# A change to a kernel

A Trainium2 kernel in Tile. Each change is traced through the code before it is run; then its result is given, and at the end why.

## The inputs

From the reference program:

~~~python
D_MODEL = 2048
BATCH = 1
SEQ = 512
DEPTH = 1
GRID_W = 64
CTX_LEN = 256
D_MIX = D_MODEL
D_S5 = D_MIX // 2
D_CONV = D_MIX - D_S5
S5_GROUP = 16
S5_GROUPS = D_S5 // S5_GROUP
S5_STATE = 64
N_DIR = 2
CONV_WIDTH = 3
D_IN = 2 * D_S5 + 4 * D_CONV
DEEPNORM_ALPHA = (2.0 * DEPTH) ** 0.25
DEEPNORM_BETA = (8.0 * DEPTH) ** -0.25
LN_EPS = 1e-6
DT_MIN = 1e-3
DT_MAX = 1e-1
kernel_name = 'hybrid_s5_shortconv_deepnorm_dit'
_drawn_inputs = setup_inputs
def setup_inputs(seed: int = 0) -> dict:
    key = jax.random.key(seed)
    ks = jax.random.split(key, 24)
    f32 = jnp.float32
    def nrm(k, shape, s):
        return s * jax.random.normal(k, shape, f32)
    s5_a = (DEPTH, N_DIR, S5_GROUPS, S5_STATE)
    s5_b = (DEPTH, N_DIR, S5_GROUPS, S5_STATE, S5_GROUP)
    s5_c = (DEPTH, N_DIR, S5_GROUPS, S5_GROUP, S5_STATE)
    n_idx = jnp.arange(S5_STATE, dtype=f32)
    return {
        'x': nrm(ks[0], (BATCH, SEQ, D_MODEL), 1.0),
        'c': nrm(ks[1], (BATCH, D_MODEL), 1.0),
        'ctx': nrm(ks[2], (BATCH, CTX_LEN, D_MODEL), 1.0),
        'c_ctx': nrm(ks[3], (D_MODEL,), 1.0),
        'w_ada': nrm(ks[4], (DEPTH, D_MODEL, 3 * D_MODEL), 0.5 * D_MODEL ** -0.5),
        'b_ada': nrm(ks[5], (DEPTH, 3 * D_MODEL), 0.02),
        'w_in': nrm(ks[6], (DEPTH, D_MODEL, D_IN), D_MODEL ** -0.5),
        's5_a_re': -0.5 + nrm(ks[7], s5_a, 0.01),
        's5_a_im': math.pi * n_idx + nrm(ks[8], s5_a, 0.01),
        's5_log_dt': jax.random.uniform(ks[9], (DEPTH, N_DIR, S5_GROUPS), f32,
                                        math.log(DT_MIN), math.log(DT_MAX)),
        's5_b_re': nrm(ks[10], s5_b, (2 * S5_GROUP) ** -0.5),
        's5_b_im': nrm(ks[11], s5_b, (2 * S5_GROUP) ** -0.5),
        's5_c_re': nrm(ks[12], s5_c, S5_STATE ** -0.5),
        's5_c_im': nrm(ks[13], s5_c, S5_STATE ** -0.5),
        's5_d': nrm(ks[14], (DEPTH, D_S5), 1.0),
        'w_glu': nrm(ks[15], (DEPTH, D_S5, D_S5), D_S5 ** -0.5),
        'b_glu': nrm(ks[16], (DEPTH, D_S5), 0.02),
        'conv_w': nrm(ks[17], (DEPTH, CONV_WIDTH, D_CONV), CONV_WIDTH ** -0.5),
        'conv_b': nrm(ks[18], (DEPTH, D_CONV), 0.02),
        'w_out': nrm(ks[19], (DEPTH, D_MIX, D_MODEL), DEEPNORM_BETA * D_MIX ** -0.5),
        'ln_g': 1.0 + nrm(ks[20], (DEPTH, D_MODEL), 0.02),
        'ln_b': nrm(ks[21], (DEPTH, D_MODEL), 0.02),
    }
def setup_inputs(seed=0):
    import zlib
    import numpy as np
    out = dict(_drawn_inputs(seed))
    spreads = {}
    factors = {'ctx': 64.0,
     'c_ctx': 64.0,
     'b_ada': 6.986,
     's5_a_re': 64.0,
     's5_a_im': 64.0,
     's5_log_dt': 64.0,
     's5_b_re': 64.0,
     's5_b_im': 64.0,
     's5_c_re': 64.0,
     's5_c_im': 64.0,
     'w_glu': 6.407,
     'b_glu': 64.0,
     'conv_b': 32.255,
     'ln_g': 8.265,
     'ln_b': 7.949}
    for name, (base, spread) in spreads.items():
        noise = np.random.default_rng([zlib.crc32(name.encode()), seed]).standard_normal(out[name].shape)
        drawn = base * np.exp(spread * noise) if base else spread * noise
        out[name] = __import__('jax').numpy.asarray(drawn.astype(out[name].dtype))
    for name, factor in factors.items():
        out[name] = (out[name] * factor).astype(out[name].dtype)
    return out
~~~

## The kernel

This version passes the check below. Parts that the changes do not touch are left out, as marked.

~~~python
import math
from contextlib import ExitStack
import concourse.bass as bass
import concourse.tile as tile
from concourse import mybir
from concourse._compat import with_exitstack
F32 = mybir.dt.float32
F32R = mybir.dt.float32r
I32 = mybir.dt.int32
AF = mybir.ActivationFunctionType
OP = mybir.AluOpType
P = 128
D = 2048
KT = 16
SEQ = 512
CTX = 256
L = 8
NCH = 64
NCX = 32
NU = NCH + NCX
NG = 64
H = 16
ALPHA = 2.0 ** 0.25
EPS = 1e-6
MAGIC = 12582912.0
class _Clock:
    def __init__(self):
        self.t = {"pe": 0.0, "dve": 0.0, "act": 0.0, "pool": 0.0, "sp": 0.0}
        self.hw = self.floor = self.bw = 0.0
        self.last = None
        self.wr, self.rd, self.who = {}, {}, {}
    @staticmethod
    def key(x):
        return getattr(x, "tensor", x).name
    def ready(self, *xs):
        return max(self.wr.get(self.key(x), 0.0) for x in xs)
    def free(self, x):
        k = self.key(x)
        return max(self.wr.get(k, 0.0), self.rd.get(k, 0.0))
class _Pool:
    def __init__(self, cm, clock):
        self._cm, self._c, self._rings, self._all = cm, clock, {}, []
    def __enter__(self):
        self._p = self._cm.__enter__()
        self._floor = self._c.floor
        return self
    def __exit__(self, *a):
        if a[0] is None:
            self._c.floor = max([self._c.floor] + [self._c.free(t) for t in self._all])
        return self._cm.__exit__(*a)
    def tile(self, shape, dt, name, tag=None, bufs=1):
        t = self._p.tile(shape, dt, name=name, tag=tag or name, bufs=bufs)
        ring = self._rings.setdefault(tag or name, [])
        ring.append(t)
        self._all.append(t)
        self._c.rd[self._c.key(t)] = self._c.free(ring.pop(0)) if len(ring) > bufs else self._floor
        return t
class _Timed:
    def __init__(self, engine, name, clock):
        self._e, self._n, self._c = engine, name, clock
# ... lines 61 to 77 left out
    def __getattr__(self, what):
        f = getattr(self._e, what)
        def call(*a, **k):
# ... lines 81 to 97 left out
            else:
                if e == "dve" and any(c.key(x) == c.last for x in ins):
                    start += 0.12
                end = start + self.cost(what, a)
# ... lines 102 to 119 left out
):
# ... lines 121 to 123 left out
    ve, ac = _Timed(nc.vector, "dve", clk), _Timed(nc.scalar, "act", clk)
    pe, gp, sp = _Timed(nc.tensor, "pe", clk), _Timed(nc.gpsimd, "pool", clk), _Timed(nc.sync, "sp", clk)
    def pool(**k):
        return _Pool(tc.tile_pool(**k), clk)
    base = ctx.enter_context(pool(name="base", bufs=1))
    dram = ctx.enter_context(tc.tile_pool(name="dram", bufs=1, space=bass.MemoryType.DRAM))
# ... lines 130 to 132 left out
    def spill(nm, shape):
        return [dram.tile(shape, F32, name=f"{nm}{i}") for i in range(8)]
# ... lines 135 to 139 left out
    def slot(name, dt=F32):
        return base.tile([P, SEQ], dt, name=name, tag="hk", bufs=32)
    def cslot(name, dt=F32):
        return hcp.tile([P, CTX], dt, name=name, tag="hc", bufs=32)
    ident = base.tile([P, P], F32, name="ident")
    ones = base.tile([P, P], F32, name="ones")
    cs = base.tile([P, KT, 32], F32, name="cs")
    ss = base.tile([P, KT, 2, 2], F32, name="ss")
    bss = base.tile([P, KT, 2], F32, name="bss")
    cvw = base.tile([P, 8, 3], F32, name="cvw")
    cvb = base.tile([P, 8], F32, name="cvb")
    bgl = base.tile([P, 8], F32, name="bgl")
    def tt(out, a, b, op, e=None):
        (e or ve).tensor_tensor(out, a, b, op=op)
    LA, SA = 7, 2
    raws, his = {}, {}
    items = []
    def pair():
        return [base.tile([P, 512], F32R, name=nm, tag=nm, bufs=3) for nm in ("whi", "wlo")]
    def add(src, consume, alloc=pair):
        items.append((src, consume, alloc))
    st = {"load": 0, "split": 0, "pos": 0}
    def load():
        j = st["load"]
        r = base.tile([P, 512], F32, name="raw", tag="raw", bufs=5)
        sp.dma_start(r, items[j][0])
        raws[j] = r
        st["load"] += 1
    def ahead(i):
        while st["load"] < min(i + LA + 1, len(items)) or st["split"] < min(i + SA + 1, len(items)):
            if st["split"] < min(i + SA + 1, st["load"]):
                j = st["split"]
                hi, lo = items[j][2]()
                r = raws.pop(j)
                ac.activation(hi, r, AF.Copy)
                tt(lo, r, hi.bitcast(F32), OP.subtract)
                his[j] = (hi, lo)
                st["split"] += 1
            else:
                load()
    gens, pend = [], []
    def later(t, fn):
        pend.append((t + 0.5, fn))
    def bg(slack=2.0):
        while True:
# ... lines 185 to 190 left out
            for g in list(gens):
                if ck["dve"] >= ck["pe"] + slack:
                    return
                try:
                    if next(g) != "stall":
                        moved = True
                        break
# ... lines 198 to 203 left out
    def until(cond):
        while not cond():
            yield "stall"
    def drain():
        while gens or pend:
            ck["pe"] += 0.5
            bg()
    def need(cond):
        while not cond():
            ck["pe"] += 0.5
            bg()
    def run_items(upto, idle=False):
        while st["pos"] < upto and (gens or pend or not idle):
            i = st["pos"]
            ahead(i)
            items[i][1](*his.pop(i))
            st["pos"] += 1
            bg()
    PW = prm.tile([P, 2, L, NG], F32, name="PW")
    MW = prm.tile([P, 2, 2, NG], F32, name="MW")
    MC = prm.tile([P, 2, 2, NG], F32, name="MC")
    MT = [prm.tile([P, 2, 2, NG], F32, name=f"MT{i}") for i in range(5)]
    dsk = prm.tile([P, 8, 2], F32, name="dsk")
    lam = prm.tile([P, 3, NG], F32, name="lam")
    eye16 = prm.tile([P, H], F32, name="eye16")
    def make_m(m, z):
        ve.tensor_copy(m[:, 0, 0], z[:, 0])
        ve.tensor_copy(m[:, 0, 1], z[:, 0])
        ve.tensor_copy(m[:, 1, 0], z[:, 1])
        ve.tensor_scalar(m[:, 1, 1], z[:, 1], -1.0, None, op0=OP.mult)
    def bc(ap, n):
        return ap.unsqueeze(1).to_broadcast([ap.shape[0], n] + list(ap.shape[1:]))
    def cmul(o, m, z, tmp):
        tt(tmp, m, bc(z, 2), OP.mult)
        tt(o, tmp[:, 0], tmp[:, 1, ::-1], OP.add)
    def s5_params(hp):
        ve.tensor_copy(eye16, ident[:, 0:H])
        for j in range(1, 4):
            tt(eye16, eye16, ident[:, 32 * j:32 * j + H], OP.add)
        are, aim, ldt = lam[:, 0], lam[:, 1], lam[:, 2]
        n = 0
        def tmp():
            nonlocal n
            n += 1
            return hp.tile([P, NG], F32, name=f"pt{n}", tag="pt", bufs=22)
        def ts(o, a, s1, s2, o1, o2=None):
            if o2 is None:
                ve.tensor_scalar(o, a, s1, None, op0=o1)
            else:
                ve.tensor_scalar(o, a, s1, s2, op0=o1, op1=o2)
        def stt(o, a, s, b, o1, o2):
            ve.scalar_tensor_tensor(o, a, s, b, op0=o1, op1=o2)
        def rnd(o, a, mul, off):
            ts(o, a, mul, off, OP.mult, OP.add)
            ts(o, o, MAGIC, None, OP.add)
            ts(o, o, MAGIC, None, OP.subtract)
        def exp(o, v):
            xc, k, r, y, m = tmp(), tmp(), tmp(), tmp(), tmp()
            ki = hp.tile([P, NG], I32, name=f"ki{n}", tag="ki", bufs=2)
            ts(xc, v, -87.0, 88.0, OP.max, OP.min)
            rnd(k, xc, 1.44269504088896341, 0.0)
            yield 0
            stt(r, k, -0.693359375, xc, OP.mult, OP.add)
            stt(r, k, 2.12194440e-4, r, OP.mult, OP.add)
            ts(y, r, 1.9875691500e-4, None, OP.mult)
            for cf in (1.3981999507e-3, 8.3334519073e-3, 4.1665795894e-2, 1.6666665459e-1, 0.5, 1.0):
                stt(y, y, cf, r, OP.add, OP.mult)
                yield 0
            ts(y, y, 1.0, None, OP.add)
            ts(k, k, 127.0, 8388608.0, OP.add, OP.mult)
            ve.tensor_copy(ki, k)
            tt(y, y, ki.bitcast(F32), OP.mult)
            ts(m, v, -87.0, None, OP.is_ge)
            tt(o, y, m, OP.mult)
        yield from until(lambda: st["pos"] > 18)
        dt, e, th = tmp(), tmp(), tmp()
        yield from exp(dt, ldt)
        yield 0
        tt(th, are, dt, OP.mult)
        yield from exp(e, th)
        yield 0
        tt(th, aim, dt, OP.mult)
        k, r, z, s, c = tmp(), tmp(), tmp(), tmp(), tmp()
        rnd(k, th, 0.636619772367581343, 0.0)
        stt(r, k, -1.5703125, th, OP.mult, OP.add)
        stt(r, k, -4.837512969970703125e-4, r, OP.mult, OP.add)
        stt(r, k, -7.54978995489188e-8, r, OP.mult, OP.add)
        tt(z, r, r, OP.mult)
        ts(s, z, -1.9515295891e-4, 8.3321608736e-3, OP.mult, OP.add)
        tt(s, s, z, OP.mult)
        stt(s, s, -1.6666654611e-1, z, OP.add, OP.mult)
        tt(s, s, r, OP.mult)
        tt(s, s, r, OP.add)
        ts(c, z, 2.443315711809948e-5, -1.388731625493765e-3, OP.mult, OP.add)
        tt(c, c, z, OP.mult)
        stt(c, c, 4.166664568298827e-2, z, OP.add, OP.mult)
        stt(c, c, -0.5, z, OP.add, OP.mult)
        ts(c, c, 1.0, None, OP.add)
        yield 0
        k2, k4, m1, m2, m3, sn, cn = (tmp() for _ in range(7))
        rnd(k2, k, 0.5, -0.25)
        stt(m1, k2, -2.0, k, OP.mult, OP.add)
        rnd(k4, k2, 0.5, -0.25)
        stt(m2, k4, -2.0, k2, OP.mult, OP.add)
        tt(m3, m1, m2, OP.mult)
        stt(m3, m3, -2.0, m1, OP.mult, OP.add)
        tt(m3, m3, m2, OP.add)
        ts(m2, m2, -2.0, 1.0, OP.mult, OP.add)
        ts(m3, m3, -2.0, 1.0, OP.mult, OP.add)
        ts(k2, m1, -1.0, 1.0, OP.mult, OP.add)
        tt(sn, s, k2, OP.mult)
        tt(k4, c, m1, OP.mult)
        tt(sn, sn, k4, OP.add)
        tt(cn, c, k2, OP.mult)
        tt(k4, s, m1, OP.mult)
        tt(cn, cn, k4, OP.add)
        tt(sn, sn, m2, OP.mult)
        tt(cn, cn, m3, OP.mult)
        yield 0
        pw = [hp.tile([P, 2, NG], F32, name=f"pw{i}", tag="pw", bufs=3) for i in range(3)]
        t4 = hp.tile([P, 2, 2, NG], F32, name="pt4")
        a1 = hp.tile([P, 2, NG], F32, name="a1")
        cf = hp.tile([P, 2, NG], F32, name="cf")
        tt(a1[:, 0], e, cn, OP.mult)
        tt(a1[:, 1], e, sn, OP.mult)
        M1 = hp.tile([P, 2, 2, NG], F32, name="M1")
        make_m(M1, a1)
        nr, dn, u1, u2 = tmp(), tmp(), tmp(), tmp()
        ts(nr, a1[:, 0], -1.0, None, OP.add)
        tt(dn, are, are, OP.mult)
        tt(u1, aim, aim, OP.mult)
        tt(dn, dn, u1, OP.add)
        ve.reciprocal(dn, dn)
        tt(u1, nr, are, OP.mult)
        tt(u2, a1[:, 1], aim, OP.mult)
        tt(u1, u1, u2, OP.add)
        tt(cf[:, 0], u1, dn, OP.mult)
        tt(u1, a1[:, 1], are, OP.mult)
        tt(u2, nr, aim, OP.mult)
        tt(u1, u1, u2, OP.subtract)
        tt(cf[:, 1], u1, dn, OP.mult)
        make_m(MC, cf)
        yield 0
        cmul(pw[2], M1, cf, t4)
        make_m(MW, pw[2])
        yield 0
        cur = pw[0]
        ve.memset(cur[:, 0], 1.0)
        ve.memset(cur[:, 1], 0.0)
        for i in range(8):
            gp.tensor_copy(PW[0:64, :, 7 - i, :], cur[0:64])
            gp.tensor_copy(PW[64:128, :, i, :], cur[64:128])
            if i == 0:
                cur = a1
            else:
                nx = pw[1 + i % 2]
                cmul(nx, M1, cur, t4)
                cur = nx
            yield 0
        for i in range(5):
            make_m(MT[i], cur)
            if i < 4:
                nx = pw[1 + i % 2]
                cmul(nx, MT[i], cur, t4)
                cur = nx
            yield 0
    def head():
        with pool(name="head", bufs=1) as hp, \
                pool(name="hps", bufs=1, space=bass.MemoryType.PSUM) as ps:
            c2 = hp.tile([P, KT, 2], F32, name="c2")
            sp.dma_start(c2, c2_in)
            jp = hp.tile([P, P], I32, name="jp")
            gp.iota(jp, pattern=[[1, P]], base=0, channel_multiplier=-1)
            ve.tensor_scalar(ident, jp, 0.0, None, op0=OP.is_equal)
            gp.memset(ones, 1.0)
            gp.memset(cs, 0.0)
            ac.activation(cs[:, :, 0:2], c2, AF.Silu)
            xt = {}
            def load_x(q):
                t = hp.tile([P, D], F32, name="xt", tag="wa", bufs=7)
                if q == 0:
                    for f in range(4):
                        sp.dma_start(t[:, f * 512:(f + 1) * 512], x_in[0:P, f * 512:(f + 1) * 512])
                    xt[q] = t
                    return
                sp.dma_start(t, x_in[q * P:(q + 1) * P] if q < 4 else ctx_in[(q - 4) * P:(q - 3) * P])
                xt[q] = t
            def load_ada(k, hf):
                t = hp.tile([P, D], F32, name="wa", tag="wa", bufs=7)
                (ac if k + hf == 0 else gp).dma_start(t, wada_ss[k, hf])
                return t.rearrange("p (k c) -> p k c", k=8)
            epst = hp.tile([P, 1], F32, name="epst")
            ve.memset(epst, EPS)
            ev = 0
            order = [(k, hf) for k in range(KT) for hf in range(2)]
            wa = {}
            nload = 0
            def ada_ahead(n):
                nonlocal nload
                while nload < min(n, len(order)):
                    wa[order[nload]] = load_ada(*order[nload])
                    nload += 1
            for q in range(6):
                load_x(q)
            acc = [ps.tile([P, 512], F32, name=f"acc{i}") for i in range(6)]
            aps = ps.tile([P, 512], F32, name="aps")
            cps = ps.tile([P, 512], F32, name="cps")
            for k in range(KT):
                if k < 14:
                    xl[k], xc[k] = slot("xl"), cslot("xc")
                else:
                    xl[k] = hp.tile([P, SEQ], F32, name=f"xl{k}")
                    xc[k] = hp.tile([P, CTX], F32, name=f"xc{k}")
            sts, rss = {}, {}
            def stats(q):
                stt = hp.tile([P, 4, 6], F32, name="bst", tag="bst", bufs=2)
                mv = hp.tile([P, 2], F32, name="mv", tag="mv", bufs=3)
                for f in range(4):
                    ve.bn_stats(stt[:, f], xt[q][:, f * 512:(f + 1) * 512])
                    yield
                ve.bn_aggr(mv, stt)
                sts[q] = mv
                rss[q] = rstd_a(hp, mv[:, 1:2], epst)
                yield
            def norm(q):
                t = xt[q]
                yield from rstd_b(rss[q], sts[q][:, 1:2])
                ve.tensor_scalar(t, t, sts[q][:, 0:1], rss[q][:, 3:4], op0=OP.subtract, op1=OP.mult)
            def turn(q):
                t = xt[q]
                for k4 in range(4):
                    b = acc[(4 * q + k4) % 6]
                    for k in range(4):
                        kk = k4 * 4 + k
                        pe.transpose(b[:, k * P:(k + 1) * P], t[:, kk * P:(kk + 1) * P], ident)
                    for k in range(4):
                        kk = k4 * 4 + k
                        dst = xl[kk][:, q * P:(q + 1) * P] if q < 4 else xc[kk][:, (q - 4) * P:(q - 3) * P]
                        ac.activation(dst, b[:, k * P:(k + 1) * P], AF.Copy)
            def ada(k, hf):
                w = wa.pop((k, hf))
                for j in range(8):
                    pe.matmul(aps[32 * (j % 4):32 * (j % 4) + 32, 0:256], cs[:, hf * 8 + j], w[:, j],
                              start=hf == 0 and j < 4, stop=hf == 1 and j > 3)
                ada_ahead(2 * k + hf + 8)
            def do_k(k, whi, wlo, ms):
                lh, ll, ch, cl = hhi[k], hlo[k], chi[k], clo[k]
                for m in ms:
                    wh, wl = whi[:, m * P:(m + 1) * P], wlo[:, m * P:(m + 1) * P]
                    la = acc[m]
                    ca = acc[4 + m // 2][:, (m % 2) * 256:(m % 2) * 256 + 256]
                    for n_, (w, a, b) in enumerate(((wh, lh, ch), (wh, ll, cl), (wl, lh, ch))):
                        first, last = k == 0 and n_ == 0, k == KT - 1 and n_ == 2
                        pe.matmul(la, w, a, start=first, stop=last)
                        pe.matmul(ca, w, b, start=first and m % 2 == 0, stop=last and m % 2 == 1,
                                  skip_group_check=True)
            hbox["do_k"] = do_k
            def combine(k):
                part = hp.tile([P, 256], F32, name="part", tag="part", bufs=2)
                ac.activation(part, aps[:, 0:256], AF.Copy)
                yield
                for f in range(2):
                    pe.transpose(cps[:, f * P:(f + 1) * P], part[:, f * P:(f + 1) * P], ident)
                s = ss[:, k]
                p4 = cps[:, 0:256].rearrange("p (f j m) -> p f m j", f=2, j=4)[:, :, 0:2]
                ve.tensor_reduce(s, p4, op=OP.add, axis=mybir.AxisListType.X)
                tt(s, s, bss[:, k].unsqueeze(2).to_broadcast([P, 2, 2]), OP.add)
                ve.tensor_scalar(s[:, 1], s[:, 1], 1.0, None, op0=OP.add)
                yield
            def modulate(k):
                hhi[k], hlo[k] = slot("hhi", F32R), slot("hlo", F32R)
                chi[k], clo[k] = cslot("chi", F32R), cslot("clo", F32R)
                for m, x, hi, lo in ((0, xl, hhi, hlo), (1, xc, chi, clo)):
                    sh, sc = ss[:, k, 0, m:m + 1], ss[:, k, 1, m:m + 1]
                    ac.activation(hi[k], x[k], AF.Identity, scale=sc, bias=sh)
                    ve.tensor_scalar(x[k], x[k], sc, sh, op0=OP.mult, op1=OP.add)
                    tt(lo[k], x[k], hi[k].bitcast(F32), OP.subtract)
            for _ in stats(0):
                pass
            ada_ahead(1)
            for q in range(6):
                todo = [norm(q)] + ([stats(q + 1)] if q < 5 else [])
                if q == 0:
                    for _ in todo.pop(0):
                        pass
                while todo:
                    for g in list(todo):
                        try:
                            next(g)
                        except StopIteration:
                            todo.remove(g)
                if q == 0:
                    ada_ahead(4)
                    sp.dma_start(bss, b_ss)
                    sp.dma_start(cvw, cv_w)
                    sp.dma_start(cvb, cv_b)
                    sp.dma_start(bgl, b_glu)
                    sp.dma_start(lam, lam_in)
                    sp.dma_start(dsk, dsk_in)
                if q == 5:
                    ada(0, 0)
                    ada(0, 1)
                    c = combine(0)
                    next(c)
                turn(q)
                if q == 2:
                    for _ in range(4):
                        load()
            halves = [(k, ms) for k in range(KT) for ms in ((0, 1), (2, 3))]
            pos = 0
            def half():
                nonlocal pos
                k, ms = halves[pos]
                ahead(k)
                do_k(k, *his[k], ms)
                pos += 1
                if ms[0] == 2:
                    his.pop(k)
                    st["pos"] += 1
                bg()
            for k in range(KT):
                if k > 0:
                    ada(k, 0)
                    if k > 1:
                        half()
                    ada(k, 1)
                    c = combine(k)
                    next(c)
                if k > 1:
                    half()
                if k == 0:
                    ahead(0)
                next(c)
                modulate(k)
            while pos < len(halves):
                half()
            drain()
            for m in range(4):
                put_u(m, acc[m], acc[4 + m // 2][:, (m % 2) * 256:(m % 2) * 256 + 256],
                      hp.tile([P, D], F32, name="ut", tag="wa", bufs=7))
    def rstd_a(pool, var, epst):
        sd = pool.tile([P, 4], F32, name="sd", tag="sd", bufs=3)
        ac.activation(sd[:, 0:1], var, AF.Sqrt, bias=epst)
        return sd
    def rstd_b(sd, var):
        ve.reciprocal(sd[:, 1:2], sd[:, 0:1])
        yield
        ve.tensor_scalar(sd[:, 2:3], var, EPS, sd[:, 1:2], op0=OP.add, op1=OP.mult)
        yield
        tt(sd[:, 2:3], sd[:, 2:3], sd[:, 1:2], OP.mult)
        yield
        ve.tensor_scalar(sd[:, 2:3], sd[:, 2:3], -0.5, 1.5, op0=OP.mult, op1=OP.add)
        yield
        tt(sd[:, 3:4], sd[:, 2:3], sd[:, 1:2], OP.mult)
        yield
    def put_u(m, lat, cx, t):
        t = t[:, :L * NU].rearrange("p (s c) -> p s c", s=L)
        ac.activation(t[:, :, 0:NCH], lat.rearrange("p (s c) -> p s c", s=L), AF.Copy)
        ve.tensor_copy(t[:, :, NCH:NU], cx.rearrange("p (s c) -> p s c", s=L))
        ac.dma_start(Ud[m].rearrange("s p c -> p s c"), t)
    hbox, OB = {}, {}
    for k in range(KT):
        add(w_u[k], None)
    for m in range(4, 8):
        box = {}
        for pc in range(4):
            def f(whi, wlo, m=m, pc=pc, box=box):
                if pc == 0:
                    box["l"], box["c"] = bank(), bank()
                mm3(box["l"], whi, wlo, pc * 4, 4, hhi, hlo, KT)
                mm3(box["c"][:, :CTX], whi, wlo, pc * 4, 4, chi, clo, KT)
                if pc == 3:
                    put_u(m, box["l"], box["c"][:, :CTX], cvp.tile([P, L * NU], F32, name="ut", tag="cvs"))
            add(w_m[m - 4, pc], f)
    def conv_items(i, idx):
        box = {}
        def fin(w, ps):
            if w == 0:
                v = cvp.tile([P, 512], F32, name="cvv", tag="cvv", bufs=2)
                ac.activation(v, ps, AF.Copy)
                box["v"] = v
            elif w == 1:
                s = cvp.tile([P, L * NU], F32, name="cvs", tag="cvs")[:, 0:640].rearrange("p (b c) -> p b c", c=NCH)
                box["s"] = s
                tt(s[:, 1:9], ps.rearrange("p (s c) -> p s c", s=L), box["v"].rearrange("p (s c) -> p s c", s=L), OP.mult)
                b0 = s[:, 0].rearrange("p (r c) -> p r c", c=8)
                b9 = s[:, 9].rearrange("p (r c) -> p r c", c=8)
                b1 = s[:, 1].rearrange("p (r c) -> p r c", c=8)
                b8 = s[:, 8].rearrange("p (r c) -> p r c", c=8)
                gp.memset(b0[:, :, 0:1], 0.0)
                gp.memset(b9[:, :, 7:8], 0.0)
                gp.tensor_copy(b0[:, :, 1:8], b8[:, :, 0:7])
                gp.tensor_copy(b9[:, :, 0:7], b1[:, :, 1:8])
                cv = cvp.tile([P, 512], F32, name="cvt", tag="cvt", bufs=2)
                box["cv"] = cv
                c3 = cv.rearrange("p (s c) -> p s c", s=L)
                ac.activation(c3, s[:, 1:9], AF.Identity, scale=cvw[:, i, 1:2], bias=cvb[:, i:i + 1])
                ve.scalar_tensor_tensor(c3, s[:, 0:8], cvw[:, i, 0:1], c3, op0=OP.mult, op1=OP.add)
                ve.scalar_tensor_tensor(c3, s[:, 2:10], cvw[:, i, 2:3], c3, op0=OP.mult, op1=OP.add)
            elif w == 2:
                tt(box["cv"], ps, box["cv"], OP.mult)
            else:
                z = cvp.tile([P, 512], F32, name="cvv", tag="cvv", bufs=2)
                ac.activation(z, ps, AF.Silu)
                cv = box["cv"]
                tt(cv, cv, z, OP.mult)
                later(clk.ready(cv), lambda: sp.dma_start(Od[i], cv))
        for w in range(4):
            for pc in range(4):
                def f(whi, wlo, w=w, pc=pc):
                    if pc == 0:
                        box["p"] = bank()
                    mm3(box["p"], whi, wlo, pc * 4, 4, hhi, hlo, KT)
                    if pc == 3:
                        fin(w, box["p"])
                add(w_m[idx + w, pc], f)
    for i in range(8):
        conv_items(i, 4 + 4 * i)
    box_z, box_g = {}, {}
    def z_items(m):
        for pc in range(4):
            def f(whi, wlo, pc=pc):
                if pc == 0:
                    box_z[m] = bank()
                mm3(box_z[m], whi, wlo, pc * 4, 4, hhi, hlo, KT)
                if pc == 3:
                    z = cvp.tile([P, 512], F32, name="cvv", tag="cvv", bufs=2)
                    ac.activation(z, box_z[m], AF.Silu)
                    later(clk.ready(z), lambda: sp.dma_start(Zd[m], z))
            add(w_m[36 + m, pc], f)
    def glu_items(m):
        for pc in range(2):
            def f(whi, wlo, pc=pc):
                if pc == 0:
                    box_g[m] = bank()
                    if m == 0:
                        need(lambda: 7 in OB["Glo"])
                    for n in ((0, 1) if m == 0 else (m + 1,) if m < 7 else ()):
                        OB["load_z"](n)
                    OB["load_oc"](m)
                mm3(box_g[m], whi, wlo, pc * 4, 4, OB["Ghi"], OB["Glo"], 8)
                if pc == 1:
                    sg = cvp.tile([P, 512], F32, name="cvt", tag="cvt", bufs=2)
                    ac.activation(sg, box_g[m], AF.Sigmoid, bias=bgl[:, m:m + 1])
                    t = cvp.tile([P, 512], F32, name="cvv", tag="cvv", bufs=2)
                    tt(t, OB["Ghi"][m].bitcast(F32), OB["Glo"][m].bitcast(F32), OP.add)
                    tt(t, t, sg, OP.mult)
                    tt(t, t, OB["zs"].pop(m), OP.mult)
                    ac.activation(OB["OSh"][m], t, AF.Copy)
                    tt(OB["OSl"][m], t, OB["OSh"][m].bitcast(F32), OP.subtract)
            add(w_glu[m, pc], f)
    for m in range(8):
        if m == 7:
            n_conv_a = len(items)
        z_items(m)
    for m in range(8):
        glu_items(m)
    n_in = len(items)
    kept, waiting = {}, set()
    def out_piece(k, b, q, box, whi, wlo):
        oh, ol = (OB["OSh"][k], OB["OSl"][k]) if k < 8 else (OB["OCh"][k - 8], OB["OCl"][k - 8])
        if k == 0:
            box[q] = bank(("mm", "bg")[b % 2])
        c = slice(q * P, (q + 1) * P)
        pe.matmul(box[q], oh[:, c], whi, start=k == 0, stop=False, skip_group_check=True)
        pe.matmul(box[q], oh[:, c], wlo, start=False, stop=False, skip_group_check=True)
        pe.matmul(box[q], ol[:, c], whi, start=False, stop=k == KT - 1, skip_group_check=True)
    for b in range(4):
        box = {}
        for k in range(KT):
            def f(whi, wlo, k=k, b=b, qs=range(4 if b < 3 else 2), box=box):
                if b == 3:
                    kept[k] = (whi, wlo)
                for q in qs:
                    out_piece(k, b, q, box, whi, wlo)
                if b == 0 and k < 8:
                    OB["oc_split"](k)
                if b < 3 and k % 2:
                    n = 8 * b + k // 2
                    OB["load_r"](n) if n < 16 else OB["load_ln"](n - 16)
                if k == KT - 1:
                    need(lambda: b in OB["gate_done"])
                    for q in qs:
                        waiting.add((q, b))
                        gens.append(OB['epi'](q, b, box[q]))
                        if b == 3:
                            gens.append(OB['final'](q))
            add(w_out[b, k], f, pair if b < 3 else lambda k=k: OB["keep"](k))
    head()
    cvp = ctx.enter_context(pool(name="cvp", bufs=1))
    mps = ctx.enter_context(pool(name="mps", bufs=1, space=bass.MemoryType.PSUM, reuse_waits="tile"))
    def mm3(o, whi, wlo, k0, nk, hi, lo, kt):
        for j in range(nk):
            k = k0 + j
            wh, wl = whi[:, j * P:(j + 1) * P], wlo[:, j * P:(j + 1) * P]
            for n_, (w, a) in enumerate(((wh, hi), (wh, lo), (wl, hi))):
                pe.matmul(o, w, a[k], start=k == 0 and n_ == 0, stop=k == kt - 1 and n_ == 2, skip_group_check=True)
    def bank(tag="mm", bufs=4):
        return mps.tile([P, 512], F32, name=tag, tag=tag, bufs=bufs)
    pp_cm = pool(name="pp", bufs=1, side="right")
    pp = pp_cm.__enter__()
    gens.append(s5_params(pp))
    run_items(32)
    drain()
    pp_cm.__exit__(None, None, None)
    hc_cm.__exit__(None, None, None)
    v_cm = pool(name="vst", bufs=1, side="right")
    V = v_cm.__enter__().tile([P, 65, 2, NG], F32, name="vst")
    s5_cm = pool(name="s5", bufs=1, side="right")
    s5 = s5_cm.__enter__()
    def flat(name, tag, n, bufs=1, size=None):
        return s5.tile([P, size or n], F32, name=name, tag=tag, bufs=bufs)[:, :n]
    def b_bar(i, raw, mul):
        t4 = flat("bt4", "t2", 512, size=1024).rearrange("p (w r g h) -> p w r g h", w=2, r=2, g=8)
        b4 = s5.tile([P, 2, 8, H], F32, name="bb", tag="bb")
        cmul4(b4, mul, raw, t4, i)
        return b4
    def cmul4(o, m, z, t4, i):
        for w in range(2):
            tt(t4[:, w], m[:, w, :, 8 * i:8 * i + 8].unsqueeze(3).to_broadcast([P, 2, 8, H]), z, OP.mult)
        tt(o, t4[:, 0], t4[:, 1, ::-1], OP.add)
    def load_uu(i):
        u = s5.tile([P, 8, NU], F32, name="uu", tag="uu", bufs=2)
        gp.dma_start(u, Ud[i].rearrange("s (h g) c -> (s h) g c", g=8))
        return u
    def load_par(src, i, nm):
        t = s5.tile([P] + list(src.shape[2:]), F32, name=nm, tag=nm, bufs=2 if nm == "cr" else 1)
        gp.dma_start(t, src[:, i])
        return t
    def outer(pw, i, terms, o, t1, op):
        def pz(r, z):
            a = pw[:, r, :, 8 * i:8 * i + 8].rearrange("p s g -> p g s").unsqueeze(3).to_broadcast([P, 8, L, H])
            return a, z.unsqueeze(2).to_broadcast([P, 8, L, H])
        tt(o, *pz(*terms[0]), OP.mult)
        yield 0
        tt(t1, *pz(*terms[1]), OP.mult)
        yield 0
        tt(o, o, t1, op)
        yield 0
    def tab(nm, tag):
        return flat(nm, tag, 1024).rearrange("p (g s h) -> p g s h", g=8, s=L)
    t_done, w_done, k_done, y_done, g_done = set(), set(), set(), set(), set()
    marks = {"tree": 1e9, "scan": False}
    def phase_w():
# ... lines 748 to 750 left out
        def turn(i, wr, wi):
            pbs = []
            for q in range(4):
                pb = bank("bg", 4)
                for g in range(2):
                    for r, w in enumerate((wr, wi)):
                        pe.transpose(pb[:, (2 * g + r) * P:(2 * g + r + 1) * P],
                                     w[:, 2 * q + g].rearrange("p s h -> p (s h)"), ident)
                pbs.append(pb)
            later(ck["pe"], lambda: t_done.add(i))
            later(clk.ready(*pbs), lambda: turn_out(i, pbs))
        def turn_out(i, pbs):
            wt = [flat("wt", t, 1024).rearrange("p (g c) -> p g c", g=8) for t in ("t8a", "t8b")]
            for q, pb in enumerate(pbs):
                p4 = pb.rearrange("p (g r c) -> p r g c", g=2, r=2)
                for r in range(2):
                    ac.activation(wt[r][:, 2 * q:2 * q + 2], p4[:, r], AF.Copy)
            wts[i] = wt
            later(clk.ready(*wt, uu[i]), lambda: states(i))
# ... lines 770 to 782 left out
        def states_out(i, pbs):
            cv = flat("cv", f"q{i % 2}", 512, size=1024).rearrange("p (c r g) -> p c r g", r=2, g=8)
            for q, p4 in enumerate(pbs):
                g0 = 8 * i + 2 * q
                vo = V[:, 1:65, :, g0:g0 + 2].rearrange("p c r g -> p g r c")
                co = cv[:, :, :, 2 * q:2 * q + 2].rearrange("p c r g -> p g r c")
                ac.activation(vo[0:64], p4[0:64, :, :, 0:NCH], AF.Copy)
                ac.activation(vo[64:128, :, :, ::-1], p4[64:128, :, :, 0:NCH], AF.Copy)
                ac.activation(co[0:64], p4[0:64, :, :, NCH:NU], AF.Copy)
                ac.activation(co[64:128, :, :, ::-1], p4[64:128, :, :, NCH:NU], AF.Copy)
            n = NCX
            cur = cv
# ... lines 795 to 830 left out
    def phase_scan():
        yield from until(lambda: ck["pe"] > marks["tree"])
        for c in range(64):
            ts = []
            for hf in range(2):
                g = slice(32 * hf, 32 * hf + 32)
                t4 = s5.tile([P, 2, 2, 32], F32, name=f"sc{hf}", tag=f"sc{hf}", bufs=2)
# ... lines 838 to 845 left out
    def phase_y():
        yield from until(lambda: ck["pe"] > marks["tree"])
        br, cr = {}, {}
        def prefetch(i):
            br[i] = load_par(bt_in, i, "br")
            cr[i] = load_par(ct_in, i, "cr")
        prefetch(0)
        PV = [flat(f"pv{d}", f"t9{'ab'[d]}", 1024).rearrange("p (r l g) -> p r l g", r=2, l=L) for d in range(2)]
        for d in range(2):
            for h in range(2):
                src = PW[64 * d:64 * d + 64]
                ac.activation(PV[d][64 * h:64 * h + 64], src[:, :, ::-1] , AF.Copy)
        bfw = []
        for i in range(2):
            bfw.append([s5.tile([P, 144], F32, name=f"{nm}{i}", tag=f"{nm}{i}") for nm in ("bf", "bw")])
# ... lines 861 to 863 left out
        def kern(i, vr, vi, bf, bw):
            kp = bank("bg", 4)
            k5 = kp[:, 0:480].rearrange("p (q c) -> p q c", q=2)
            for q in range(2):
                for part, (v, lw) in enumerate(((vr, bf), (vi, bw))):
                    for j in range(4):
                        g = 4 * q + j
                        o = k5[32 * j:32 * j + 32, q, 112 - 112 * part:240 - 112 * part]
                        pe.matmul(o, lw[:, g * H:g * H + 32], v[:, g].rearrange("p s h -> p (s h)"),
                                  start=q + part == 0, stop=q + part == 2, skip_group_check=True)
            later(ck["pe"], lambda: k_done.add(i))
            later(clk.ready(k5), lambda: kern_out(i, k5, vr, vi))
        def kern_out(i, k5, vr, vi):
            ks = flat("ks", "q2", 480, size=512).rearrange("p (q c) -> p q c", q=2)
            ac.activation(ks, k5, AF.Copy)
            for q in range(2):
                ve.scalar_tensor_tensor(ks[:, q, 112:128], eye16, dsk[:, i, q:q + 1], k5[:, q, 112:128],
                                        op0=OP.mult, op1=OP.add)
            ac.dma_start(Kd[i].rearrange("q p c -> p q c"), ks)
            later(clk.ready(Kd[i]), lambda: gens.insert(0, kern_in(i, vr, vi)))
        def kern_in(i, vr, vi):
# ... lines 885 to 895 left out
            for r in range(2):
                for d in range(2):
                    o = hxx[64 * r:64 * r + 64, d]
                    ac.activation(o[:, :, ::-1] if d else o, V[64 * d:64 * d + 64, 0:64, r, gs].rearrange("p c g -> p g c"),
                                  AF.Copy)
            later(clk.ready(tl, uu, hxx), lambda: outp(i, vr, vi, tl, uu, hxx))
        def outp(i, vr, vi, tl, uu, hxx):
            yp = bank("bg", 4)
            for g in range(8):
                o = yp[64 * (g % 2):64 * (g % 2) + 64, 128 * (g // 2):128 * (g // 2) + 128]
                ops = [(hxx[:, r, g], v[:, g].rearrange("p s h -> p (s h)")) for r, v in enumerate((vr, vi))]
                for n, (w, a) in enumerate(ops + [(uu[:, g, 0:NCH], tl[:, g])]):
                    pe.matmul(o, w, a, start=g < 2 and n == 0, stop=g > 5 and n == 2, skip_group_check=True)
            later(clk.ready(yp), lambda: y_out(i, yp))
            later(ck["pe"], lambda: y_done.add(i))
        def y_out(i, yp):
            if i > 0 and i - 1 not in g_done:
                later(ck["pe"] + 0.5, lambda: y_out(i, yp))
                return
            ys = flat("ys", "q3", 512)
            ac.activation(ys, yp, AF.Copy)
            later(clk.ready(ys), lambda: y_turn(i, ys))
        def y_turn(i, ys):
            yt = bank("bg", 4)
            for q in range(4):
                pe.transpose(yt[:, q * P:(q + 1) * P], ys[:, q * P:(q + 1) * P], ident)
            ud = flat("ud", "q3", 512)
            def fin():
                ac.activation(ud, yt, AF.Gelu_apprx_tanh)
                ac.dma_start(Gd[i], ud.rearrange("p (g c) -> p g c", g=8))
                g_done.add(i)
            later(clk.ready(yt), fin)
# ... lines 928 to 956 left out
    OSh = [ep.tile([P, SEQ], F32R, name=f"OSh{i}") for i in range(8)]
    OSl = [ep.tile([P, SEQ], F32R, name=f"OSl{i}") for i in range(8)]
    gate = ep.tile([P, D], F32, name="gate")
    def gslot(name):
        return ep.tile([P, SEQ], F32R, name=name, tag="gs", bufs=16)
    Ghi, Glo = {}, {}
    def g_load():
        ts = {}
        def ld(i):
            t = ep.tile([P, SEQ], F32, name="graw", tag="graw", bufs=2)
            sp.dma_start(t, Gd[i].rearrange("(t h) g c -> (h g) t c", t=L))
            ts[i] = (t, clk.ready(t))
# ... lines 969 to 971 left out
        for i in range(8):
            t, when = ts[i]
            yield from until(lambda: ck["pe"] > when)
            Ghi[i], Glo[i] = gslot("ghi"), gslot("glo")
            ac.activation(Ghi[i], t, AF.Copy)
            tt(Glo[i], t, Ghi[i].bitcast(F32), OP.subtract)
            if i + 2 < 8:
# ... lines 979 to 981 left out
    def gate_bg():
        ws = {}
        def ld(n):
            if n < 64:
                ws[n] = ep.tile([P, 512], F32, name="gw", tag="wk", bufs=12)
                gp.dma_start(ws[n], wada_g[n // 16, :, n % 16])
        yield from until(lambda: 7 in Glo and ck["pe"] >= clk.ready(Glo[7]))
        sp.dma_start(gate, bass.AP(tensor=b_g.tensor, offset=b_g.offset, ap=[[0, P], [1, D]]))
        for n in range(8):
            ld(n)
        for b in range(4):
            acc = ep.tile([P, 512], F32, name="gacc", tag="gacc")
            for k in range(KT):
# ... lines 995 to 1001 left out
                yield 0
            yield from until(lambda: ck["pe"] >= clk.ready(acc) + 2.0 and not waiting)
            p = (st["pos"] - n_in) // KT
            pb = bank("bg" if p < 0 else ("bg", "mm")[p % 2])
# ... lines 1006 to 1011 left out
    def keep(k):
        def one(h):
            n = 2 * k + h
            if n < 12:
                return ep.tile([P, 512], F32R, name="wk", tag="wk", bufs=12)
            if n < 20:
                return slot("wk", F32R)
            if n < 26:
                tag, p = (("graw", ep), ("zs", ep), ("cvv", cvp))[(n - 20) // 2]
                return p.tile([P, 512], F32R, name="wk", tag=tag, bufs=2)
            return base.tile([P, 512], F32R, name="wk", tag=("whi", "wlo")[h], bufs=3)
        return one(0), one(1)
    def load_z(m):
        zs[m] = ep.tile([P, SEQ], F32, name="zs", tag="zs", bufs=2)
        sp.dma_start(zs[m], Zd[m])
    def load_oc(m):
        OC[m] = slot("oc")
        sp.dma_start(OC[m], Od[m])
# ... lines 1030 to 1032 left out
    def oc_split(i):
        OCh[i], OCl[i] = gslot("och"), gslot("ocl")
        ac.activation(OCh[i], OC[i], AF.Copy)
        tt(OCl[i], OC[i], OCh[i].bitcast(F32), OP.subtract)
    run_items(n_in)
    R, lg, lb = {}, [], []
    def load_r(n):
        b, q = divmod(n, 4)
        R[q, b] = slot("res")
        sp.dma_start(R[q, b], x_in[q * P:(q + 1) * P, b * 512:(b + 1) * 512])
    def load_ln(n):
        lst, src = ((lg, ln_g), (lb, ln_b))[n % 2]
        b = n // 2
        t = slot("lnp")
        sp.dma_start(t, bass.AP(tensor=src.tensor, offset=src.offset + b * 512, ap=[[0, P], [1, 512]]))
        lst.append(t)
    bst = cvp.tile([P, 4, 4, 6], F32, name="obst")
    epst = cvp.tile([P, 1], F32, name="oeps")
    ve.memset(epst, EPS)
    def epi(q, b, ps):
        sl = slice(b * 512, (b + 1) * 512)
        t = cvp.tile([P, 512], F32, name="ept", tag="cvt", bufs=2)
        tt(t, ps, gate[:, sl], OP.mult)
        waiting.discard((q, b))
        yield 0
        ve.scalar_tensor_tensor(R[q, b], R[q, b], ALPHA, t, op0=OP.mult, op1=OP.add)
        ve.bn_stats(bst[:, q, b], R[q, b])
        yield 0
    def final(q):
        mv = cvp.tile([P, 2], F32, name="omv", tag="omv", bufs=2)
# ... lines 1063 to 1065 left out
        for _ in rstd_b(sd, mv[:, 1:2]):
            pass
        rs = sd[:, 3:4]
        nb = cvp.tile([P, 1], F32, name="onb", tag="onb", bufs=2)
# ... lines 1070 to 1096 left out
    def wtile(w, n):
        k, m = w.shape
        return asc(w.reshape(k // (P * n), n, P, m // P, P).transpose(3, 0, 2, 1, 4)).reshape(m // P, k // (P * n), P, n * P)
# ... lines 1100 to 1104 left out
    def hg(a, axis):
        a = np.moveaxis(a, axis, -1)
        a = a.reshape(a.shape[:-1] + (8, 8, H)).swapaxes(-1, -2).reshape(a.shape)
        return np.moveaxis(a, -1, axis)
# ... lines 1109 to 1120 left out
    def bpar(re, im, perm):
        t = np.stack([re[0], im[0]]).transpose(perm)
        return asc(t.reshape(P, 2, 8, 8, H).transpose(0, 2, 1, 3, 4))
# ... lines 1124 to 1150 left out
def kernel(**inputs):
# ... lines 1152 to 1158 left out
    for name, a in _layout(inputs).items():
        arrays[f"in_{name}_dram"] = a
        args.append(nc.dram_tensor(f"in_{name}_dram", a.shape, _mybir.dt.from_np(a.dtype), kind="ExternalInput").ap())
    args.append(nc.dram_tensor("out_0_dram", (SEQ, D), _mybir.dt.float32, kind="ExternalOutput").ap())
# ... lines 1163 to 1168 left out
~~~

## The check

Each version is built for the chip and then run in the instruction-level simulator with its race detector on. The run must end, and the outputs must be finite and agree with the reference within bounds. A version can fail by a data race, a semaphore race, a deadlock, NaN or inf, wrong values, a read of memory that it has not written, or a refusal by the build. The simulator fills memory that was never written with NaN and refuses most reads of bytes that still belong to an earlier tile. Tile gives a tile its slot at its first write; tiles of one tag take their slots in the order in which the code first writes them, while other ready work may be reordered; a deadlock over slots is found when the kernel is built.

## Change 1, to the kernel above

~~~diff
--- before.py
+++ after.py
@@ -405,6 +405,8 @@
                     nload += 1
             for q in range(6):
                 load_x(q)
+            for _ in range(3):
+                load()
             acc = [ps.tile([P, 512], F32, name=f"acc{i}") for i in range(6)]
             aps = ps.tile([P, 512], F32, name="aps")
             cps = ps.tile([P, 512], F32, name="cps")
@@ -439,7 +441,10 @@
                     for k in range(4):
                         kk = k4 * 4 + k
                         dst = xl[kk][:, q * P:(q + 1) * P] if q < 4 else xc[kk][:, (q - 4) * P:(q - 3) * P]
-                        ac.activation(dst, b[:, k * P:(k + 1) * P], AF.Copy)
+                        if q == 5 and k % 2:
+                            ve.tensor_copy(dst, b[:, k * P:(k + 1) * P])
+                        else:
+                            ac.activation(dst, b[:, k * P:(k + 1) * P], AF.Copy)
             def ada(k, hf):
                 w = wa.pop((k, hf))
                 for j in range(8):
@@ -500,15 +505,16 @@
                     sp.dma_start(bgl, b_glu)
                     sp.dma_start(lam, lam_in)
                     sp.dma_start(dsk, dsk_in)
-                if q == 5:
+                if q == 4:
                     ada(0, 0)
                     ada(0, 1)
                     c = combine(0)
                     next(c)
+                if q == 5:
+                    next(c)
                 turn(q)
-                if q == 2:
-                    for _ in range(4):
-                        load()
+                if q == 5:
+                    ahead(0)
             halves = [(k, ms) for k in range(KT) for ms in ((0, 1), (2, 3))]
             pos = 0
             def half():
@@ -531,9 +537,8 @@
                     next(c)
                 if k > 1:
                     half()
-                if k == 0:
-                    ahead(0)
-                next(c)
+                if k > 0:
+                    next(c)
                 modulate(k)
             while pos < len(halves):
                 half()
~~~

### Trace

1. The hunks, in order.
 - a: three `load()` calls (tag `raw`, 5 slots, SP queue) now follow the six `load_x`.
 - b: in `turn(5)`, odd k leaves `acc` banks through `ve.tensor_copy` instead of `ac.activation`; the destination is `xc[kk][:, 128:256]`.
 - c: `ada(0,0)`, `ada(0,1)` and the first `next(c)` move from q=5 to q=4 (`aps`, `part`, tag `wa`). The second `next(c)` moves to q=5 before `turn(5)` (`cps`, `ss`).
 - d: the four `load()` calls at q=2 go, and `ahead(0)` runs after `turn(5)`.
 - e: in the k loop, `ahead(0)` and the k=0 `next(c)` go.

2. Hunk a: do the items exist when `load()` runs? `for k in range(KT): add(w_u[k], None)` stands above the call `head()`, so `items[0..2]` are present. `head` defines `load_x` and `load_ada`, but no local `load`, so the outer one is called. Raws 0, 1 and 2 take three of five fresh slots in `base`, which exists by then. Their DMAs wait for no slot release, so on SP no slot wait of theirs holds up the later `bss`, `cvw`, `lam` and `dsk` loads.

3. Hunk d with the counters: `ahead(0)` has `st["load"]=3`, `st["split"]=0`. The loop runs while load < 8 or split < 3. Trip 1: split 0 < min(3,3), so raw 0 is popped and `hi, lo` are written. Trips 2 and 3 split 1 and 2, which fills the three `whi` and three `wlo` slots. The next five trips load 3 to 7. Loads 3 and 4 take the two unused raw slots; 5, 6 and 7 follow splits 0, 1 and 2, whose reads are already in the code. After that load=8, split=3. The old path started at load=4 and reached the same state. No split takes a fourth `whi` slot before `do_k(0)` has been issued: `half()` calls `ahead(0)` at pos 0 with split already 3, `his.pop(0)` comes at the second half, and split 3 is asked for by `ahead(1)` afterwards. `his[0]` exists before its first read.

4. Hunk c, tag `wa` with 7 slots. First writes in code order: xt0..xt5 (6), then `ada_ahead(1)` writes item 0 = (0,0) into the seventh. At q=0 `ada_ahead(4)` writes items 1, 2, 3, which need releases of xt0, xt1, xt2; those come after `turn(0)`, `turn(1)`, `turn(2)`. At q=4 `ada(0,0)` now calls `ada_ahead(8)`: items 4, 5, 6, 7 need four more releases, namely xt3, wa(0,0), wa(0,1) and xt4. `ada(0,1)` calls `ada_ahead(9)`: item 8 needs xt5.

5. Could that be a cycle? Items 7 and 8 are written in the code before `turn(4)`, and before `norm(5)` and `turn(5)`, which still use xt4 and xt5. All these loads are on the Pool queue: `(ac if k + hf == 0 else gp)`. A cycle needs something that xt4 or xt5 requires to sit behind them there. `norm(5)` uses DVE, and its Sqrt came from `stats(5)` during q=4. `turn` uses PE, then ACT and DVE. The remaining Pool work, `iota` and the two memsets, was issued earlier. `ada(0,1)` reads item 1, which is ahead of item 4 on Pool and needs only xt0. So turns 4 and 5 finish without items 4..8, and their releases follow. The q=0 batch already waits for a turn two iterations later in the same form.

6. Are the operands of `ada(0, *)` ready at q=4? `cs` is memset on Pool, then written by the Silu activation. wa(0,0) arrives from ACT's queue and wa(0,1) from Pool. `w = wa.pop((k, hf))` finds both keys, because `ada_ahead(4)` ran at q=0. The start flags on `aps` are unchanged: `start=hf == 0 and j < 4` starts each of the four 32-partition quadrants once, and j=4..7 accumulate. Between the two `ada` calls no instruction writes `aps`.

7. `combine(k)` has two yields. The first `next(c)` copies `aps` to `part`; the second, at q=5, transposes into `cps`, reduces into `ss[:, 0]` and adds `bss[:, 0]`. `bss` was loaded at q=0. No other `combine` is created in between, so `c` is the same generator and has not run out. `modulate(0)` reads `ss[:, 0]` later, after its two writers. For k ≥ 1, `c = combine(k)`, one `next(c)` and the guarded second remain. The guard `if k > 0` skips only k=0, so no coefficient is missed or computed twice. `ada(1,0)` writes `aps` again after the `part` copy, a hazard tracked on the tile.

8. Hunk b: does splitting one bank between ACT and DVE collide? For k4=0, q=5, `b = acc[20 % 6] = acc[2]`. Four transposes fill columns 0..511; ACT then reads 0..127 and 256..383, while DVE reads 128..255 and 384..511. That is one 2 KiB bank in all four quadrants. The Trainium skill, on PSUM, states that two engines on one bank and quadrant raise a collision even when both only read and the columns are disjoint, so the hazard is real if unordered. Here each `acc` tile is one tensor allocated through the pool, and Tile serializes any same-bank pair of two engines within a tensor. The reads are therefore ordered, at the cost of overlap. The last trip, k4=3, uses `acc[23 % 6] = acc[5]` and behaves alike.

9. Bank reuse: `do_k(0, ...)` starts new groups in `acc[0..5]` after the k=1 modulate. Those matmuls must wait for both readers, and the accesses are recorded on the same tile. `cps` and `aps` are separate one-bank tiles, so moving the combine touches no `acc` bank. PSUM still holds 6+1+1 = 8 banks.

10. Operand legality: DVE may read fp32 PSUM, and SBUF output at fp32 is plain. `dst` is [128,128] against a [128,128] source. For q=5 the index `(q - 4) * P` gives 128:256 of a 256-wide tile. The columns are disjoint from those written at q=4, and `modulate` reads `xc[k]` after both halves.

11. Tag `hc`: are first writes reordered? `xc[0..13]` are first written in `turn(4)` in order 0..13, by ACT as before, since the DVE branch needs q=5. `chi` and `clo` still come only in `modulate`. With 32 slots, 14 xc plus 18 fill them through k=8; k=9 needs released slots, and xc0..xc8 have had their last reads. Tag `hk` is likewise untouched.

12. Clock effects: `_Timed` feeds `ck`, which decides how background generators interleave. Its `call` and `cost` are partly left out. Inside `head`, no generator has been appended and no `later` is called by the printed head code, so `bg()` has nothing to move. After `head` the shift can change interleaving, but printed gates such as `until`, `need`, `y_done` and `g_done` are emission conditions rather than fixed instants. No printed line ties correctness to the old time.

13. Weighing: the riskiest new access is the ACT and DVE sharing of one `acc` bank in `turn(5)`, closed by same-bank serialization within the tensor. Second are the early `ada_ahead(8)` and `ada_ahead(9)`, whose loads wait on turns 4 and 5; the Pool queue carries nothing behind them that those turns need. Counters, generator steps and data sources all agree. The forecast is a pass, with a small residue for the unseen clock code.

Verdict before the run: it passes the check (chance of passing: 90 in 100).

### Result

The version passed the check.

## Why change 1 passed

A near version read memory that it had not written, or went out of bounds:

~~~text
RuntimeError: Attempt to read data for sbuf tensor ss_111 (id: 9) accessed memory that's uninitialized
~~~

From that version to this one:

~~~diff
--- before.py
+++ after.py
@@ -538,4 +538,5 @@
                 if k > 1:
                     half()
+                if k > 0:
                     next(c)
                 modulate(k)
~~~

The place most easily broken is the coefficient chain of k = 1. `combine(k)` fills `ss[:, k]` only between its first and second `yield`. For k = 0 the second `next(c)` now runs at `if q == 5:` before `turn(q)`, so the k loop must skip k = 0 but still run it for k = 1 to 15. The line `if k > 0:` above `next(c)` does exactly that.

In the near version `next(c)` had no guard of its own and stood inside `if k > 1:`, after `half()`. At k = 1 the generator stopped after the `part` copy, and `modulate(1)` passed `ss[:, 1, 0, m:m + 1]` and `ss[:, 1, 1, m:m + 1]` as bias and scale to an activation. Nothing had written them. The message names tensor `ss_111` as uninitialized but not the reading instruction; by the printed code of `head`, `modulate(1)` is the first to read a part of `ss` that was never written. The rule comes from the check: a version can fail by a read of memory that it has not written.

The shared `acc` bank in `turn(5)` is kept safe by Tile's ordering of same-bank accesses of two engines within a tensor; the Trainium skill's PSUM page says unordered ones collide, even reads. The simulator pass does not settle that for the chip (not run).

The trace in hindsight. The forecast was right. Step 7 decided it: it counted two yields and found that `if k > 0` skips only k = 0, which is what the near version got wrong for k = 1. Step 7 has one false count: "after its two writers". Three instructions write `ss[:, 0]`: the `tensor_reduce`, the `tt` with `bss`, and the `tensor_scalar` that adds 1.0 to `s[:, 1]`. All three precede the second yield, so the conclusion stands. Step 5 argued that the Pool loads waiting on turns 4 and 5 form no cycle, and step 13 still kept them as the second risk; the build and run settle that no deadlock arises. Step 12 partly rests on left-out clock lines, and the pass settles its doubt for this run. Step 13 named the bank sharing as riskiest, ahead of the generator guard.

To carry over. When one advance of a multi-yield generator is moved out of a loop for its first trip, count the advances each trip still gets, above all the second trip, and check that the block the call sits in covers every remaining trip before its results are read.
